# A change to a kernel

A Trainium2 kernel in raw Bass. Each change is traced through the code before it is run; then its result is given, and at the end why.

## The inputs

From the reference program:

~~~python
D_MODEL = 1024
BATCH = 1
SEQ = 256
DEPTH = 1
HEAD_DIM = 64
N_HEADS_NA = 8
N_HEADS_DIL = 8
D_NA = N_HEADS_NA * HEAD_DIM
D_DIL = N_HEADS_DIL * HEAD_DIM
D_MIX = D_NA + D_DIL
GRID_W = 64
NA_ROWS_MAX = 8
NA_COLS = 16
DIL_CONFIGS = ((128, 1), (512, 4), (2048, 16))
Q_BLOCK = 128
PEER_HEADS = 8
PEER_NKEYS = 128
PEER_N = PEER_NKEYS * PEER_NKEYS
PEER_DKEY = 256
PEER_TOPK = 16
PEER_TOKEN_BLOCK = 128
EPS = 1e-6
DEPTH_2 = 2
D_MIX_2 = D_MODEL
GLA_HEADS = 4
GLA_DK = 64
GLA_DV = 128
GLA_WIDTH = GLA_HEADS * GLA_DV
GLA_KEY_WIDTH = GLA_HEADS * GLA_DK
GLA_GATE_RANK = 16
GLA_GATE_TEMP = 16.0
GLA_CHUNK = 64
MLA_HEADS = 4
MLA_NOPE = 128
MLA_ROPE = 64
MLA_QK = MLA_NOPE + MLA_ROPE
MLA_DV = 128
MLA_WIDTH = MLA_HEADS * MLA_DV
MLA_Q_RANK = 256
MLA_KV_RANK = 128
ROPE_THETA = 10000.0
IN_SPLITS = (GLA_KEY_WIDTH, GLA_KEY_WIDTH, GLA_WIDTH, GLA_GATE_RANK, GLA_WIDTH,
             MLA_Q_RANK, MLA_KV_RANK, MLA_ROPE, MLA_WIDTH)
D_IN = sum(IN_SPLITS)
def setup_inputs(seed=0):
    out = dict(first_inputs(seed))
    for name, value in second_inputs(seed + 1).items():
        if name != "x":
            out[name + "_2"] = value
    return out
def setup_inputs(seed=0):
    import zlib
    import numpy as np
    out = dict(_drawn_inputs(seed))
    spreads = {}
    factors = {'norm1_g': 2.939,
     'out_norm_na_g': 3.858,
     'out_norm_dil_g': 3.702,
     'b_gla_gate_2': 8.0,
     'gla_norm_g_2': 4.926,
     'mla_q_norm_g_2': 8.0,
     'mla_kv_norm_g_2': 8.0,
     'q_head_g_2': 8.0,
     'k_head_g_2': 8.0}
    for name, (base, spread) in spreads.items():
        noise = np.random.default_rng([zlib.crc32(name.encode()), seed]).standard_normal(out[name].shape)
        drawn = base * np.exp(spread * noise) if base else spread * noise
        out[name] = __import__('jax').numpy.asarray(drawn.astype(out[name].dtype))
    for name, factor in factors.items():
        out[name] = (out[name] * factor).astype(out[name].dtype)
    return out
~~~

## The kernel

This version passes the check below. Parts that the changes do not touch are left out, as marked.

~~~python
from contextlib import ExitStack
import numpy as np
import concourse.bass as bass
from concourse import mybir
ALU = mybir.AluOpType
ACT = mybir.ActivationFunctionType
F32 = mybir.dt.float32
BF16 = mybir.dt.bfloat16
U32 = mybir.dt.uint32
I32 = mybir.dt.int32
AX = mybir.AxisListType
P = 128
S = 256
NT = S // P
D = 1024
KD = D // P
# ... lines 17 to 19 left out
NH = 16
GRID_W = 64
ROWS = S // GRID_W
RPB_R, RPB_C = 15, 31
PH = 8
NKEY = 128
TOPK = 16
# ... lines 27 to 32 stand in the diff
GH, GDK, GDV, GCH = 4, 64, 128, 64
GATE_TEMP = 16.0
MH, NOPE, ROPE, MDV = 4, 128, 64, 128
QK = NOPE + ROPE
QR, KVR = 256, 128
D_IN = 2512
LR = 16
# ... lines 40 to 43 left out
for _name, _w in (("ident", 128), ("na_window", 512), ("segment", 256), ("same_chunk", 128),
# ... lines 45 to 48 left out
def shape_constants():
# ... lines 50 to 59 left out
    put("na_window", np.where(inside, 0.0, NEG)[::-1].reshape(P, -1))
# ... lines 61 to 73 left out
class Banks:
# ... lines 75 to 80 left out
    def plan(self, name, bank=None):
        if bank is None:
            bank, self.next = self.next, (self.next + 1) % self.width
        self.jobs[name] = (bank, self.uses[bank], self.base is not None)
# ... lines 85 to 93 left out
def front_schedule():
# ... lines 95 to 99 left out
    for h in range(NH + 2):
# ... lines 101 to 122 left out
        if h >= NH:
            out.append(("half", 0, h - NH, 0))
    return out + [("half", 1, t, 0) for t in range(NT)]
def y_schedule():
    out = [("ada", 10), ("oT", 1)]
    for t in range(NT):
        out += [("half", ch, t, 1) for ch in range(2)]
        if t == 0:
            out += [("skT", 0), ("ada", 11)]
    return out
def router_schedule():
    return [("first", 0), ("hT", 1), ("sc", 0, 0), ("first", 1), ("pq", 1, 0), ("pq", 1, 1), ("sc", 0, 1), ("pq", 2, 0)]
def late_router():
    return [[("pq", 2, 1)], [("sc", 0, 2), ("sc", 1, 0), ("sc", 1, 1)], [("pq", 3, 0)], [("sc", 1, 2)],
            [("pq", 3, 1)], [("sc", 0, 3), ("sc", 1, 3)]]
def mla_schedule():
    return [("ms", 0), ("ms", 1), ("cT2", 0), ("mPT", 0), ("ms", 2), ("first half", 0, 0), ("mPT", 1), ("mPV", 0), ("ms", 3),
            ("first half", 1, 0), ("mPT", 2), ("mPV", 1), ("mPT", 3), ("mPV", 2), ("mPV", 3)]
def plan_banks():
# ... lines 142 to 148 left out
    for job in front_schedule():
# ... lines 150 to 165 left out
        elif kind == "half":
            b.plan(("y", i, job[2]))
        elif kind in ("ada", "S", "PT"):
            b.plan(job)
    for job in y_schedule():
# ... lines 171 to 175 left out
        elif job[0] == "skT":
            b.plan(("skT",))
    b.next, b.width = 0, 4
    for g in range(2):
        b.plan(("hT", 0, g))
    for job in router_schedule():
        if job[0] == "hT":
            for g in range(2):
                b.plan(("hT", 1, g), 6 + g)
        else:
            b.plan(job)
    for jobs in late_router():
        for job in jobs:
            b.plan(job)
    for t in range(NT):
        for half in range(2):
            b.plan(("h", t, half), (4 if t == 0 else 0) + half)
            b.plan(("peer", t, half), (6 if t == 0 else 2) + half)
# ... lines 194 to 226 left out
    for kind, *rest in mla_schedule():
# ... lines 228 to 234 left out
        elif kind == "first half":
# ... lines 236 to 245 left out
class Chain:
    def __init__(self, eng, sem):
        self.eng, self.sem, self.n, self.turn = eng, sem, 0, None
# ... lines 249 to 251 left out
    def wait(self):
        self.eng.wait_ge(self.sem, self.n if self.turn is None else self.turn * self.per + self.n)
# ... lines 254 to 261 left out
def program(nc, x, c, ada_w, ada_b, norm1_g, w_in, na_rpb, out_norm_na_g, out_norm_dil_g, w_out, norm2_g,
            peer_wq, peer_subkeys, peer_u, peer_v, final_g, positions_2, norm_g_2, w_in_2, w_gla_gate_up_2,
# ... lines 264 to 266 left out
    with ctx:
        def sb(name, shape, dt=F32):
            return ctx.enter_context(nc.sbuf_tensor(name, shape, dt))
        def sem(name):
            return ctx.enter_context(nc.semaphore(name))
# ... lines 272 to 274 left out
        wring = sb("wring", [P, 4, 4096])
        xrow = sb("xrow", [P, NT, D])
        hrow = sb("hrow", [P, NT, D])
        hT = sb("hT", [P, KD, S])
        modb = sb("modb", [P, 6, D])
        gains = sb("gains", [P, 3, D])
        R = sb("R", [P, 16384])
        vec_rows = sb("vec_rows", [24, P])
# ... lines 283 to 293 stand in the diff
        small = sb("small", [P, 256])
        def region(at, *shape, dt=F32):
            n = int(np.prod(shape))
            v = R[:, at:at + n] if dt == F32 else R[:, at:at + n].bitcast(dt)
            names = "abcd"[:len(shape)]
            return v if len(shape) == 1 else v.rearrange(
                f"p ({' '.join(names)}) -> p {' '.join(names)}", **dict(zip(names[1:], shape[1:])))
# ... lines 301 to 309 left out
        ada_sum = [modb[:, 0, 0:512], modb[:, 0, 512:1024], modb[:, 1, 512:1024]]
        junk1 = modb[:, 1, 0:512].bitcast(BF16)
        bias = region(0, NH, NT, S)
        qkT = region(8192, 16, S)
        vrow = region(12288, NT, D)
        na_raw = [hrow[:, :, :].rearrange("p a b -> p (a b)").rearrange("p (h s) -> p h s", h=8), region(14336, 8, S)]
# ... lines 316 to 325 left out
        best_v = region(10368, 2, TOPK)
        best_j = region(10400, 2, TOPK, dt=U32)
        best_ab = region(10432, 2, 2, TOPK, dt=U32)
        picked = region(10496, 2, 2, TOPK)
        shifted = region(10560, 2, TOPK)
        third_queries = region(10592, KD, 512)
# ... lines 332 to 337 stand in the diff
        ones = gates[:, 0:P]
        M = modb[:, :, :].rearrange("p a b -> p (a b)")
        def mod_region(at, *shape):
            n = int(np.prod(shape))
            names = "abcd"[:len(shape)]
            return M[:, at:at + n].rearrange(
# ... lines 344 to 411 left out
        act_step, dve_step, pool_step = sem("act_step"), sem("dve_step"), sem("pool_step")
# ... lines 413 to 420 left out
        masked_ready = sem("masked_ready")
        exp_ready = sem("exp_ready")
        pv_done = sem("pv_done")
        x_ready = sem("x_ready")
        softmax_shift = sem("softmax_shift")
        gate_exp = sem("gate_exp")
# ... lines 427 to 434 stand in the diff
        diag_ready = sem("diag_ready")
        v_free = sem("v_free")
        exp_gate = sem("exp_gate")
        dve_to_act = sem("dve_to_act")
        dve_to_pe = sem("dve_to_pe")
        m_masked, m_exp, m_pv = sem("m_masked"), sem("m_exp"), sem("m_pv")
# ... lines 441 to 445 left out
        def claim(pe, job, l=None):
            b, n = banks.before(job, l)
            if l is not None or n > 0:
# ... lines 449 to 452 left out
        def await_full(eng, job, l=None):
            b, n = banks.before(job, l)
            eng.wait_ge(bank_full[b], n + 1)
            return bank[b]
        def free(ins, job):
            ins.then_inc(bank_free[banks.jobs[job][0]], 1)
        def drained(eng, job, l=None):
            b, n = banks.before(job, l)
            eng.wait_ge(bank_free[b], n + 1)
        def wait_alone(eng):
            eng.sem_inc(waits_passed, 1)
# ... lines 464 to 468 left out
        for place, job in ([(i, ("ada", i)) for i in range(4)]
                           + [(0, ("qk", 0, 1)), (1, ("qk", 1, 1)), (2, ("ada", 4)), (3, ("v", 2, 1)), (0, ("qk", 3, 1)),
                              (1, ("ada", 5)), (2, ("ada", 6)), (3, ("qk", 4, 1)), (0, ("ada", 7)), (1, ("v", 5, 1)),
                              (2, ("ada", 8)), (3, ("ada", 9)), (0, ("y", 0, 1)), (1, ("y", 1, 1)), (2, ("ada", 10)),
                              (3, ("ada", 11)), (2, ("first", 1)), (3, ("pq", 1, 1))]):
            w = {"ada": ada_w, "qk": w_in, "v": w_in, "y": w_out, "first": peer_wq, "pq": peer_wq}[job[0]]
            chunk = {"ada": lambda: ADA[job[1]], "first": lambda: 0}.get(job[0], lambda: job[1])()
# ... lines 476 to 486 left out
        def landed2(eng, n, l):
# ... lines 488 to 490 left out
            eng.wait_ge(w_landed[s], l * per + 16 * W1_USES[s] + here)
# ... lines 492 to 495 left out
        def _(sp):
            occupant = {}
            for n, (w, a, job, place) in enumerate(W1):
# ... lines 499 to 510 left out
                if job == ("first", 1):
# ... lines 512 to 531 left out
            sp.wait_ge(u_free, NG * GROUP)
            sp.wait_ge(v_free, NG * GROUP - 6)
            for n in range(4):
                if n == 2:
                    sp.wait_ge(v_free, NG * GROUP)
                layer_chunk(n, 0)
            with sp.Fori(0, LAYERS - 1) as l:
# ... lines 539 to 548 left out
            sp.dma_start(out[0, 0:P, :], xrow[:, 0, :]).then_inc(out_done, 16)
            sp.wait_ge(last_half_left, 1)
            sp.dma_start(out[0, P:S, 0:512], xrow[:, 1, 0:512]).then_inc(out_done, 16)
            sp.wait_ge(x_ready, NT * (3 + LAYERS))
            sp.dma_start(out[0, P:S, 512:1024], xrow[:, 1, 512:1024]).then_inc(out_done, 16)
            sp.wait_ge(out_done, 48)
        @block.gpsimd
        def _(pool):
            chain = Chain(pool, pool_step)
            chain.step(pool.memset(minus_half, -0.5))
            chain.link(pool.memset(modb[:, 2:6, :].rearrange("p a b -> p (a b)"), 0.0))
            pool.dma_start(modb[0:1, 2:6, :].rearrange("p a b -> p (a b)"), ada_b[:, 2 * D:6 * D]).then_inc(adab_landed, 16)
# ... lines 561 to 577 left out
            pool.dma_start(skrow[:, :, :], peer_subkeys[0].rearrange("s n d -> n s d")).then_inc(sk_landed, 16)
# ... lines 579 to 581 left out
                             (q_head_g_2, QK), (k_head_g_2, QK)):
                    pool.dma_start(gains2[:, at:at + n], g[l].partition_broadcast(P)).then_inc(gains2_landed, 16)
                    at += n
                pool.dma_start(bgate, b_gla_gate_2[l].rearrange("(a p) -> p a", p=P), allow_slow_non_contiguous=True).then_inc(gains2_landed, 16)
                pool.dma_start(up[0:LR, :, :], w_gla_gate_up_2[l].rearrange("k (a m) -> k a m", a=2)).then_inc(gains2_landed, 16)
            def gather(dst, table, index, landed):
# ... lines 588 to 604 stand in the diff
                    if ahead == 2:
                        pool.wait_ge(ids_ready, 1)
                    if ahead < NG and ahead % GPP == 0:
                        pool.wait_ge(ids_ready, ahead // GPP + 1)
                    for s in range(GROUP):
                        if ahead < NG:
                            u_rows(ahead, s)
                        v_rows(n, s)
            def inverse_rms(n, *norms):
                pool.wait_ge(squares_ready, n)
                wait_alone(pool)
                for sums, _, dim in norms:
                    chain.step(pool.tensor_scalar(sums, sums, 1.0 / dim, EPS, ALU.mult, ALU.add))
# ... lines 618 to 625 left out
            for t in range(NT):
                inverse_rms(3 + t, (ss[:, t:t + 1], rstd[:, t:t + 1], D))
# ... lines 628 to 630 left out
            for s in range(GROUP):
                if s % (GROUP // 2) == 0:
                    await_full(pool, ("y", s // (GROUP // 2), 1))
                u_rows(0, s, first=True)
            for k in range(PIECES):
                piece(k)
            inverse_rms(5, (ss[:, 1:2], rstd[:, 1:2], D))
            def layer(l, last=False):
                inverse_rms(l * 5 + 6, (ss[:, 5:6], rstd[:, 5:6], D))
# ... lines 640 to 642 left out
                if not last:
                    pool.wait_ge(gains2_used, l + 1)
                    load_gains(l + 1)
                    inverse_rms(l * 5 + 10, (ss[:, 4:5], rstd[:, 4:5], D))
# ... lines 647 to 649 left out
        def _(act):
# ... lines 651 to 654 left out
            act.dma_start(xrow[:, :, :], x[0].rearrange("(t p) d -> p t d", p=P)).then_inc(x_landed, 16)
            act.dma_start(vec_rows[0:16, :], ada_b[0, 0:2 * D].rearrange("(k p) -> k p", p=P)).then_inc(vec_landed, 16)
            act.dma_start(vec_rows[16:24, :], norm1_g[0].rearrange("(k p) -> k p", p=P)).then_inc(vec_landed, 16)
            def squares(srcs, cols, junk=junk1):
                for src, i in zip(srcs, cols):
                    w = int(np.prod(src.shape[1:]))
                    chain.link(act.activation(junk[:, 0:w], src, ACT.Square, accum_out=ss[:, i:i + 1]))
                act.sem_inc(squares_ready, 1)
            def rms(srcs, dim, cols, junk=junk1):
                for src, i in zip(srcs, cols):
                    w = int(np.prod(src.shape[1:]))
                    chain.link(act.activation(junk[:, 0:w], src, ACT.Square, accum_out=ss[:, i:i + 1]))
                a, b = cols[0], cols[-1] + 1
                chain.link(act.activation(ss[:, a:b], ss[:, a:b], ACT.Ln, scale=1.0 / dim, bias=eps))
                act.activation(rstd[:, a:b], ss[:, a:b], ACT.Exp, scale=-0.5).then_inc(rstd_ready, 1)
# ... lines 670 to 674 left out
            a, b = CONST["na_window"]
            act.dma_start(na_window[:, :, :].rearrange("p t s -> p (t s)"), shape_const[:, a:b]).then_inc(const_landed, 16)
# ... lines 677 to 679 left out
            rms([xrow[:, t, :] for t in range(NT)], D, [0, 1], junk)
            def evac_T(kind, l=None, tiles=range(NT), groups=range(2)):
                for t in tiles:
                    for g in groups:
                        pb = await_full(act, (kind, t, g), l)
                        free(act.activation(hT[:, 4 * g:4 * g + 4, t * P:(t + 1) * P], quad(pb[:, :]), ACT.Copy), (kind, t, g))
            def ada_out(i):
                n = ADA[i]
                pb = await_full(act, ("ada", i))
                free(act.activation(modb[:, n // 2, (n % 2) * 512:(n % 2 + 1) * 512], pb[:, :], ACT.Copy), ("ada", i))
# ... lines 690 to 708 left out
            def norm_heads(g):
                act.wait_ge(heads_ready, g + 1)
                squares([hrow[:, t, g * 512:(g + 1) * 512] for t in range(NT)], [2 * g, 2 * g + 1])
            def evac_oT(g):
                for t in range(NT):
                    pb = await_full(act, ("oT", t, g))
                    columns = backwards(quad(pb[:, :])) if g == 0 else quad(pb[:, :])
                    free(act.activation(hT[:, 4 * g:4 * g + 4, t * P:(t + 1) * P], columns, ACT.Copy), ("oT", t, g))
# ... lines 717 to 745 left out
            def rows_to_psum(t):
                act.wait_ge(rows_ready, 3 * NT + t + 1)
                for half in range(2):
                    pb = claim(act, ("h", t, half))
                    full(act.activation(pb[:, :], hrow[:, t, half * 512:(half + 1) * 512], ACT.Copy), ("h", t, half))
            for t in range(NT):
                act.wait_ge(x_ready, t + 1)
                squares([xrow[:, t, :]], [t])
                if t == 0:
                    ada_out(11)
                    evac_T("hT", None, [0])
# ... lines 757 to 760 left out
            def gelu(n, b):
                act.wait_ge(u_free, (n + 1) * GROUP)
                act.activation(g8[:, b, :], a8[:, b, :], ACT.Gelu).then_inc(gelu_ready, 1)
            def diagonals(n, b, first=False):
                act.wait_ge(weights_ready, n + 1)
                for s in range(GROUP):
                    if not first:
                        act.wait_ge(v_free, (n - 2) * GROUP + s + 1)
                    act.activation(diag[b][:, s, :], ident, ACT.Copy, scale=w8[:, b, s:s + 1]).then_inc(diag_ready, 1)
# ... lines 770 to 773 left out
            def evac_queries(job):
                pb = await_full(act, job)
                if job[0] == "first":
# ... lines 777 to 781 left out
            def evac_router(job):
                if job[0] == "sc":
# ... lines 784 to 786 left out
            for job in router_schedule():
                if job[0] == "hT":
                    evac_T("hT", None, [1])
                elif job == ("pq", 2, 0):
                    gelu(0, 0)
                    diagonals(0, 0, first=True)
# ... lines 793 to 795 left out
                if job == ("sc", 0, 0):
# ... lines 797 to 799 left out
            def piece(k, first=False, last=False, finish=False, early=None):
                for b in range(GPP):
                    if not (first and b == 0):
                        gelu(k * GPP + b, b % 2)
                        diagonals(k * GPP + b, b % 2, first and b < 2)
                    if early is not None and 0 < GPP * early + b <= len(late_router()):
                        for job in late_router()[GPP * early + b - 1]:
                            evac_router(job)
                    if finish and b == 1:
                        norm_after(0)
                    if finish and b == 2:
                        act.wait_ge(x_ready, NT + 2)
                        rms([xrow[:, 0, :]], D, [4])
                    if b == (1 if first else 0) and not last:
                        exponentials_of_gates(k + 1)
            def norm_after(t):
                act.wait_ge(x_ready, NT + 2 * t + 1)
                if t == 0:
                    rms([xrow[:, t, :]], D, [t])
                else:
                    squares([xrow[:, t, :]], [t])
            piece(0, first=True, early=0)
            piece(1, early=1)
            rows_to_psum(1)
            with act.Fori(2, PIECES // NT) as k:
                piece(k)
            piece(PIECES // NT, finish=True)
            with act.Fori(PIECES // NT + 1, PIECES - 1) as k:
                piece(k)
            piece(PIECES - 1, last=True)
            evac_T("zT", 0, [0])
            norm_after(1)
            def layer(l, last=False):
                act.wait_ge(x_ready, l * NT + NT * 3)
                squares([xrow[:, 1, :]], [5], junk)
# ... lines 835 to 937 left out
                if not last:
                    act.wait_ge(x_ready, l * NT + NT * 3 + 1)
                    squares([xrow[:, 0, :]], [4], junk)
                    evac_T("zT", l + 1, [0])
            with act.Fori(0, LAYERS - 1) as l:
# ... lines 943 to 947 left out
        def _(pe):
            def transpose_tile(kind, t, rows_before, l=None):
                pe.wait_ge(rows_ready, rows_before + t + 1)
                for g in range(2):
                    pb = claim(pe, (kind, t, g), l)
                    for j in range(4):
                        a = (4 * g + j) * P
                        last = pe.transpose(pb[:, j * P:(j + 1) * P], hrow[:, t, a:a + P], ident)
                    full(last, (kind, t, g))
            def tile_products(kind, jobs, w, t, l=None, first=0):
                for g in range(2):
                    drained(pe, (kind, t, g), l)
                for j, job in enumerate(jobs, first):
                    pb = claim(pe, job, l) if t == 0 else bank[banks.jobs[job][0]]
                    for i in range(2):
                        a, o = (2 * j + i) * P, i * S + t * P
                        for k in range(KD):
                            last = pe.matmul(pb[:, o:o + P], w[:, k, a:a + P], hT[:, k, t * P:(t + 1) * P],
# ... lines 966 to 968 left out
            def rows_product(job, w, n, t, l=None, k0=0, wcol=0):
                pb = claim(pe, job, l)
                for k in range(KD):
                    last = pe.matmul(pb[:, 0:n], hT[:, k, t * P:(t + 1) * P], w[:, k, wcol:wcol + n], start=k == 0, stop=k == KD - 1)
                full(last, job)
            def columns_block(job, w, j, i, modulated=False):
                pb = claim(pe, job) if i == 0 else bank[banks.jobs[job][0]]
                a = (2 * j + i) * P
                for k in range(KD):
                    if modulated and i == 0:
                        pe.wait_ge(hT_modulated, k + 1)
                    last = pe.matmul(pb[:, i * S:(i + 1) * S], w[:, k, a:a + P], hT[:, k, :], start=k == 0, stop=k == KD - 1)
# ... lines 981 to 1009 left out
            def output_half(ch, t, half):
                if ch == 0:
                    drained(pe, ("oT", t, half))
                y = ("y", ch, t)
                w = weights1(pe, ("y", ch, 1))
                pb = claim(pe, y) if half == 0 else bank[banks.jobs[y][0]]
                for k in range(4 * half, 4 * half + 4):
                    last = pe.matmul(pb[:, :], hT[:, k, t * P:(t + 1) * P], w[:, k, :], start=k == 0, stop=k == KD - 1)
                if half == 1:
# ... lines 1019 to 1055 left out
            def transpose_heads(g):
                for t in range(NT):
                    pe.wait_ge(rows_ready, NT * (g + 1) + t + 1)
                    pb = claim(pe, ("oT", t, g))
                    for j in range(4):
                        a = (4 * g + j) * P
                        last = pe.transpose(pb[:, j * P:(j + 1) * P], hrow[:, t, a:a + P], ident)
                    full(last, ("oT", t, g))
            for job in front_schedule():
# ... lines 1065 to 1088 left out
                elif kind == "half":
                    output_half(i, job[2], 0)
            def transpose_subkeys():
                pe.wait_ge(sk_landed, 16)
                pb = claim(pe, ("skT",))
                for s in range(2):
                    last = pe.transpose(pb[:, s * P:(s + 1) * P], skrow[:, s, :], ident)
                full(last, ("skT",))
            for job in y_schedule():
# ... lines 1098 to 1101 left out
                elif job[0] == "skT":
# ... lines 1103 to 1105 left out
            def first_queries(t):
                w = weights1(pe, ("first", 1))
                for g in range(2):
                    drained(pe, ("hT", t, g))
                pb = claim(pe, ("first", t))
                for i in range(4):
                    for k in range(KD):
                        last = pe.matmul(pb[:, i * P:(i + 1) * P], w[:, k, i * P:(i + 1) * P], hT[:, k, t * P:(t + 1) * P],
                                         start=k == 0, stop=k == KD - 1)
                full(last, ("first", t))
# ... lines 1116 to 1123 left out
            def score_keys(job):
                _, t, g = job
                drained(pe, ("skT",))
                if g == 0:
                    drained(pe, ("first", t))
# ... lines 1129 to 1132 left out
                for j in range(4):
                    i = 4 * g + j
                    last = pe.matmul(pb[:, j * P:(j + 1) * P], pqT[:, i, t * P:(t + 1) * P], skT[:, i % 2, :],
                                     start=True, stop=True)
                full(last, job)
            def router_step(job):
                if job[0] == "sc":
                    score_keys(job)
                else:
                    queries(job)
            transpose_tile("hT", 0, 3 * NT)
            for job in router_schedule():
                if job[0] == "first":
                    first_queries(job[1])
                elif job[0] == "hT":
# ... lines 1148 to 1160 stand in the diff
            for t in range(NT):
                if t == 0:
                    pe.wait_ge(zeros_set, 1)
                for half in range(2):
                    pb = claim(pe, ("peer", t, half))
                    pe.matmul(pb[:, :], zeros, hrow[:, t, half * 512:(half + 1) * 512], start=True, stop=False,
                              skip_group_check=True)
                if t == 0:
                    for n, jobs in enumerate(late_router()):
# ... lines 1170 to 1178 stand in the diff
                    peer_group(NG - 1, 1, t)
                for half in range(2):
                    pb = bank[banks.jobs[("peer", t, half)][0]]
                    full(pe.matmul(pb[:, :], zeros, hrow[:, t, half * 512:(half + 1) * 512], start=False, stop=True,
                                   skip_group_check=True), ("peer", t, half))
            def layer(l, final):
                def w512(n):
                    return landed2(pe, n, l).rearrange("p (k m) -> p k m", k=KD)
                def rows_part(job, w, n, t, k0, k1, wcol=0):
                    pb = claim(pe, job, l) if k0 == 0 else bank[banks.jobs[job][0]]
                    for k in range(k0, k1):
                        last = pe.matmul(pb[:, 0:n], hT[:, k, t * P:(t + 1) * P], w[:, k, wcol:wcol + n],
# ... lines 1191 to 1294 left out
                def transpose_context(t, g):
                    pb = claim(pe, ("cT2", t, g), l)
                    for j in range(4):
                        a = (4 * g + j) * P
                        last = pe.transpose(pb[:, j * P:(j + 1) * P], hrow[:, t, a:a + P], ident)
                    full(last, ("cT2", t, g))
                def output_part(ch, t, half):
                    if ch == 0:
                        drained(pe, ("cT2", t, half), l)
                    rows_part(("y2", ch, t), w512(6 + ch), 512, t, 4 * half, 4 * half + 4)
                for kind, *rest in mla_schedule():
# ... lines 1306 to 1310 left out
                    elif kind == "first half":
# ... lines 1312 to 1359 left out
        def _(dve):
# ... lines 1361 to 1385 left out
            def unit_rows():
                dve.wait_ge(rstd_ready, 1)
                for t in range(NT):
                    dve.tensor_scalar(hrow[:, t, :], xrow[:, t, :], rstd[:, t:t + 1], None, ALU.mult).then_inc(rows_ready, 1)
# ... lines 1390 to 1421 left out
            for k in range(KD):
                dve.tensor_scalar(hT[:, k, :], hT[:, k, :], gain1[:, k:k + 1], shift1[:, k:k + 1], ALU.mult, ALU.add)\
# ... lines 1424 to 1434 left out
            for s in range(2):
                chain.step(dve.tensor_scalar(turns[:, :, s, :], ang, 1 / (2 * np.pi), 0.25 * (1 - s), ALU.mult, ALU.add))
            chain.wait()
            tf = turns.rearrange("p t s f -> p (t s f)")
            chain.link(dve.tensor_scalar(tf, tf, MAGIC, None, ALU.add))
            chain.link(dve.tensor_scalar(tf, tf, MAGIC, None, ALU.subtract))
            for s in range(2):
                chain.step(dve.scalar_tensor_tensor(rope[:, :, s, :], turns[:, :, s, :], -C1, ang, ALU.mult, ALU.add))
            rf = rope[:, :, :, :].rearrange("p t s f -> p (t s f)")
            chain.wait()
            chain.link(dve.scalar_tensor_tensor(rf, tf, -C2, rf, ALU.mult, ALU.add))
            chain.link(dve.scalar_tensor_tensor(rf, tf, -C3, rf, ALU.mult, ALU.add))
            chain.link(dve.tensor_scalar(rope[:, :, 0, :], rope[:, :, 0, :], np.pi / 2, None, ALU.add))
            PI = float(np.nextafter(np.float32(np.pi), np.float32(0)))
            dve.tensor_scalar(rf, rf, PI, -PI, ALU.min, ALU.max).then_inc(ang_ready, 1)
            def neighbourhood_bias(i):
                qt, part = i // 4, i % 4
                dve.wait_ge(rpb_landed, 16 * ROWS * ROWS)
                chain.step(dve.tensor_tensor(bias[:, 2 * part:2 * part + 2, qt, :], bc(na_window[:, qt, :].unsqueeze(1), 2, S),
                                             na_raw[qt][:, 2 * part:2 * part + 2, :], ALU.subtract))
            def normalize(g):
                dve.wait_ge(exp_ready, 2 * (8 * g + 8))
                chain.link(dve.reciprocal(rinv, rsum[:, :, 8 * g:8 * g + 8]))
                for qt in range(NT):
                    pb = await_full(dve, ("O", g, qt))
                    free(dve.tensor_tensor(hrow[:, qt, g * 512:(g + 1) * 512].rearrange("p (h d) -> p h d", h=8),
# ... lines 1461 to 1465 left out
            def scale_heads(g):
                dve.wait_ge(inv_rms_ready, 1 + g)
                for t in range(NT):
                    a, i = slice(g * 512, (g + 1) * 512), 2 * g + t
                    dve.scalar_tensor_tensor(hrow[:, t, a], hrow[:, t, a], rstd[:, i:i + 1], gains[:, 2, a],
                                             ALU.mult, ALU.mult).then_inc(rows_ready, 1)
            dve.wait_ge(adab_landed, 16)
            for job in front_schedule():
# ... lines 1474 to 1476 left out
                elif kind == "S":
# ... lines 1478 to 1484 left out
                    for qt in range(NT):
                        i = 2 * (h % 2) + qt
                        ins = dve.tensor_tensor_reduce(Tm[:, h % 2, qt, :], pb[:, qt * S:(qt + 1) * S], bias[:, h, qt, :], 1.0, 3e38,
                                                       ALU.add, ALU.min, accmin[:, i:i + 1])
# ... lines 1489 to 1511 left out
            def add_gated(job, gate, ch, t, ready=None):
                pb = await_full(dve, job)
                a = slice(ch * 512, (ch + 1) * 512)
                free(dve.tensor_tensor(ytmp, pb[:, :], modb[:, gate, a], ALU.mult), job)
                drained(dve, job)
                ins = dve.tensor_tensor(xrow[:, t, a], xrow[:, t, a], ytmp, ALU.add)
                if ready is None:
# ... lines 1519 to 1525 left out
            def modulated(t):
                dve.wait_ge(x_ready, t + 1)
                dve.wait_ge(inv_rms_ready, 3 + t)
                chain.link(dve.scalar_tensor_tensor(hrow[:, t, :], xrow[:, t, :], rstd[:, t:t + 1], modb[:, 4, :], ALU.mult, ALU.mult))
                dve.tensor_tensor(hrow[:, t, :], hrow[:, t, :], modb[:, 3, :], ALU.add).then_inc(rows_ready, 1)
            for t in range(NT):
                for ch in range(2):
                    add_gated(("y", ch, t), 2, ch, t, x_ready if ch == 1 else None)
                if t == 0:
                    pb = await_full(dve, ("skT",))
                    free(dve.tensor_copy(skT[:, :, :].rearrange("p a b -> p (a b)"), pb[:, 0:2 * P]), ("skT",))
                modulated(t)
            def steps_done():
                chain.wait()
                if chain.turn is not None:
# ... lines 1541 to 1543 left out
            def choose(k, part, h0=0, h1=2):
# ... lines 1545 to 1553 left out
                elif part == 6:
                    chain.step(dve.tensor_tensor(cand[:, h0:h1, :].rearrange("p h (a b) -> p h a b", a=TOPK),
                                                 bc(top_v[:, h0:h1, 0, :].unsqueeze(3), nh, TOPK, TOPK),
                                                 bc(top_v[:, h0:h1, 1, :].unsqueeze(2), nh, TOPK, TOPK), ALU.add))
# ... lines 1558 to 1586 left out
                elif part == 15:
                    chain.step(dve.tensor_reduce(picked[:, h0:h1, :, :].rearrange("p h s k -> p (h s k)"),
                                                 hits.rearrange("p h k a -> p (h k) a"), AX.X, ALU.add))
                elif part == 16:
                    chain.step(dve.scalar_tensor_tensor(ids[:, here].rearrange("p (h k) -> p h k", h=nh), picked[:, h0:h1, 0, :],
                                                        float(NKEY), picked[:, h0:h1, 1, :], ALU.mult, ALU.add))
                    steps_done()
                    dve.sem_inc(ids_ready if h1 == 2 else first_head_ready, 1)
                else:
                    dve.wait_ge(gate_exp, k + 1)
                    wait_alone(dve)
                    chain.link(dve.tensor_reduce(gsum[:, 0:2], shifted, AX.X, ALU.add))
# ... lines 1599 to 1601 left out
            drained(dve, ("sc", 0, 0))
# ... lines 1603 to 1609 left out
            def h_psum(t):
                b0 = banks.jobs[("h", t, 0)][0]
                return psum[:, b0:b0 + 2, :].rearrange("p a b -> p (a b)")
            def await_rows(t):
                for part in range(2):
                    await_full(dve, ("h", t, part))
# ... lines 1616 to 1624 stand in the diff
                dve.tensor_tensor(w8[:, b, :], g8[:, b, :], gates[:, bass.ds(n * GROUP, GROUP)], ALU.mult).then_inc(weights_ready, 1)
            dve.wait_ge(rows_ready, 4 * NT)
            def piece(k, t, next_piece, first=False, finish=None, awaited=()):
# ... lines 1628 to 1634 stand in the diff
                            i = b * GROUP + s - (GROUP if first else 0)
                            if first and i == 0:
                                drained(dve, ("sc", 0, 1))
                            if 0 <= i < 16:
                                choose(k + 1, i)
                            if i == (15 if first else 16):
# ... lines 1641 to 1643 left out
                        if finish is not None and s in (5, 7):
# ... lines 1645 to 1653 left out
            def final_norm(t):
# ... lines 1655 to 1660 left out
                dve.scalar_tensor_tensor(xrow[:, t, :], xrow[:, t, :], rstd[:, t:t + 1], gains[:, 0, :],
                                         ALU.mult, ALU.mult).then_inc(x_ready, 1)
            def layer_norm(l, t, rms_count, x_count):
                dve.wait_ge(gains2_landed, l * 128 + 128)
                if rms_count is None:
# ... lines 1666 to 1669 left out
                dve.scalar_tensor_tensor(hrow[:, t, :], xrow[:, t, :], rstd[:, 4 + t:5 + t], g_in, ALU.mult, ALU.mult)\
                    .then_inc(rows_ready, 1)
            half = PIECES // NT
            await_rows(0)
            piece(0, 0, True, first=True, awaited=[("sc", 0, 2)])
            piece(1, 0, True, awaited=[("sc", 0, 3)] + [("sc", 1, g) for g in range(4)])
            with dve.Fori(2, half) as k:
                chain.loop(k - 2, 42)
                piece(k, 0, True)
                chain.end_loop(half - 2)
# ... lines 1680 to 1688 left out
            piece(half, 1, True, finish=finish_tile_0)
            with dve.Fori(half + 1, PIECES - 1) as k:
                chain.loop(k - (half + 1), 42)
                piece(k, 1, True)
                chain.end_loop(half - 2)
# ... lines 1694 to 1699 left out
            def layer(l, last=False):
# ... lines 1701 to 1712 left out
                for a in range(2):
                    chain.step(dve.tensor_scalar(log_a[:, a, :], pb[:, a * S:(a + 1) * S], bgate[:, a:a + 1], 0.0, ALU.add, ALU.min))
# ... lines 1715 to 1718 left out
                for a in range(2):
                    chain.step(dve.tensor_tensor_scan(bcum[:, a, :], segment, log_a[:, a, :], 0.0, ALU.mult, ALU.add))
# ... lines 1721 to 1744 left out
                for t in range(NT):
# ... lines 1746 to 1771 left out
                    chain.step(dve.tensor_tensor(kpr[:, t, HR:ROPE], kp[:, 64:96], kp[:, 96:128], ALU.add))
                    chain.wait()
                    chain.step(dve.tensor_tensor(qrr[:, t, :, 0:HR], qp[:, 0, :, :], qp[:, 1, :, :], ALU.subtract))
                    chain.step(dve.tensor_tensor(qrr[:, t, :, HR:ROPE], qp[:, 2, :, :], qp[:, 3, :, :], ALU.add))
# ... lines 1776 to 1790 left out
                for i in (1, 2):
                    pb = await_full(dve, ("U", i), l)
                    for a in range(2):
                        ins = dve.scalar_tensor_tensor(state[:, i, a, :], state[:, i - 1, a, :], e4[:, a, i, GCH - 1:GCH],
                                                       pb[:, a * GDV:(a + 1) * GDV], ALU.mult, ALU.add)
# ... lines 1796 to 1803 left out
                for odd in range(2):
                    pb = await_full(dve, ("go", odd), l)
                    o = hrow[:, :, 0:512].rearrange("p t (a o d) -> p t a o d", a=2, o=2)[:, :, :, odd, :]
# ... lines 1807 to 1810 left out
                for t in range(NT):
                    o = hrow[:, t, 0:512].rearrange("p (h d) -> p h d", h=GH)
                    chain.link(dve.tensor_tensor(o, o, bc(g_gla.unsqueeze(1), GH, GDV), ALU.mult))
                    drained(dve, ("gg", t), l)
                    chain.step(dve.tensor_tensor(hrow[:, t, 0:512], hrow[:, t, 0:512], silu_g[:, t, :], ALU.mult))
# ... lines 1816 to 1818 left out
                for kind, h, *_ in mla_schedule():
                    if kind == "ms":
# ... lines 1821 to 1824 left out
                        for qt in range(NT):
                            a, n = (0, P) if qt == 0 else (P, S)
                            i = 2 * (h % 2) + qt
                            ins = dve.tensor_tensor_reduce(mT[:, h % 2, a:a + n], pb[:, a:a + n], causal[:, a:a + n], -QK ** -0.5, 3e38,
                                                           ALU.add, ALU.min, accmin[:, i:i + 1])
# ... lines 1830 to 1887 left out
~~~

## The check

Each version is built for the chip and then run in the instruction-level simulator with its race detector on. The run must end, and the outputs must be finite and agree with the reference within bounds. A version can fail by a data race, a semaphore race, a deadlock, NaN or inf, wrong values, a read of memory that it has not written, or a refusal by the build. The simulator fills memory that was never written with NaN and refuses most reads of bytes that still belong to an earlier tile.

## Change 1, to the kernel above

~~~diff
--- before.py
+++ after.py
@@ -27,6 +27,7 @@
 SLOTS = PH * TOPK
 GROUP = 8
 NG = NT * SLOTS // GROUP
+DEEP = 8
 PIECES = NT * PH // 2
 GPP = NG // PIECES
 LAYERS = 2
@@ -283,11 +284,13 @@
         vec = sb("vec", [P, 24])
         gain1 = sb("gain1", [P, KD])
         shift1 = sb("shift1", [P, KD])
-        na_window = sb("na_window", [P, NT, S])
+        early = sb("early", [P, D])
+        last_row = sb("last_row", [P, D])
         pT = sb("pT", [P, 2, 512])
         const = sb("const", [P, NCONST - NT * S])
-        skrow = sb("skrow", [P, 2, P])
-        skT = sb("skT", [P, 2, P])
+        na_window = early[:, 0:512].rearrange("p (t s) -> p t s", t=NT)
+        skrow = early[:, 512:768].rearrange("p (s d) -> p s d", s=2)
+        skT = early[:, 768:1024].rearrange("p (s d) -> p s d", s=2)
         ids = sb("ids", [P, NT * SLOTS], U32)
         gates = sb("gates", [P, NT * SLOTS])
         rope = sb("rope", [P, NT, 2, ROPE // 2])
@@ -332,6 +335,25 @@
         ytmp = region(14688, 512)
         urow = wring[:, 0:2, :].rearrange("p a (b d) -> p (a b) d", d=D)
         vgat = wring[:, 2:4, :].rearrange("p a (b d) -> p (a b) d", d=D)
+        third_rows = region(10592, 4, D)
+        fourth_row = hT[:, :, :].rearrange("p a b -> p (a b)").rearrange("p (r d) -> p r d", d=D)
+        second_u = [third_rows[:, s, :] for s in range(4)] + [modb[:, s, :] for s in range(4)]
+        second_v = [region(0, 4, D)[:, s, :] for s in range(4)] + [fourth_row[:, s, :] for s in range(2)] + [early[:, :], last_row[:, :]]
+        def second(n, b):
+            return b % 2 == 0 and (not isinstance(n, int) or n >= DEEP)
+        def u_place(n, b, s):
+            return second_u[s] if second(n, b) else urow[:, s, :]
+        def v_place(n, b, s):
+            return second_v[s] if second(n, b) else vgat[:, s, :]
+        def rows_landed(eng, sems, n, b, s, pair=None):
+            if pair is None:
+                pair = n // 2
+            if second(n, b):
+                eng.wait_ge(sems[GROUP + s], pair * 16 - 16 * (DEEP // 2 - 1))
+            elif isinstance(n, int) and n < DEEP:
+                eng.wait_ge(sems[s], 16 * (n + 1))
+            else:
+                eng.wait_ge(sems[s], pair * 16 + 16 * (DEEP // 2 + 1))
         diag = [modb[:, 4, :].rearrange("p (s m) -> p s m", m=P), region(15200, GROUP, P)]
         fourth_queries = modb[:, 0:4, :].rearrange("p a b -> p (a b)").rearrange("p (k m) -> p k m", k=KD)
         zeros = pT[:, 0, 0:P]
@@ -427,8 +449,8 @@
         ids_ready = sem("ids_ready")
         first_head_ready = sem("first_head_ready")
         queries_landed = {2: sem("third_queries_landed"), 3: sem("fourth_queries_landed")}
-        u_landed = [sem(f"u_landed{i}") for i in range(GROUP)]
-        v_landed = [sem(f"v_landed{i}") for i in range(GROUP)]
+        u_landed = [sem(f"u_landed{i}") for i in range(2 * GROUP)]
+        v_landed = [sem(f"v_landed{i}") for i in range(2 * GROUP)]
         u_free = sem("u_free")
         gelu_ready = sem("gelu_ready")
         weights_ready = sem("weights_ready")
@@ -588,17 +610,20 @@
                 wait_alone(pool)
                 pool.indirect_dma_start(dst, None, table, bass.IndirectOffsetOnAxis(index, 0)).then_inc(landed, 16)
             def u_rows(n, s, first=False):
-                if not first:
-                    pool.wait_ge(u_free, (n - 1) * GROUP + s + 1)
+                if n == DEEP:
+                    if s == 0:
+                        await_full(pool, ("sc", 1, 3))
+                elif not first:
+                    pool.wait_ge(u_free, (n - (1 if n < DEEP else 2)) * GROUP + s + 1)
                 i = n * GROUP + s
-                gather(urow[:, s, :], peer_u[0], ids[:, i:i + 1], u_landed[s])
+                gather(u_place(n, n, s), peer_u[0], ids[:, i:i + 1], u_landed[s + GROUP * second(n, n)])
             def v_rows(n, s):
-                if n > 0:
-                    pool.wait_ge(v_free, (n - 1) * GROUP + s + 1)
-                elif s % (GROUP // 2) == 0:
+                if 0 < n < DEEP or n > DEEP:
+                    pool.wait_ge(v_free, (n - (1 if n < DEEP else 2)) * GROUP + s + 1)
+                elif n == 0 and s % (GROUP // 2) == 0:
                     await_full(pool, ("first", 1) if s == 0 else ("pq", 1, 1))
                 i = n * GROUP + s
-                gather(vgat[:, s, :], peer_v[0], ids[:, i:i + 1], v_landed[s])
+                gather(v_place(n, n, s), peer_v[0], ids[:, i:i + 1], v_landed[s + GROUP * second(n, n)])
             def piece(k):
                 for n in range(k * GPP, (k + 1) * GPP):
                     ahead = n + 1
@@ -1148,13 +1173,13 @@
                     transpose_tile("hT", 1, 3 * NT)
                 else:
                     router_step(job)
-            def peer_group(n, b, t):
+            def peer_group(n, b, t, pair=None):
                 pb = [bank[banks.jobs[("peer", t, half)][0]] for half in range(2)]
                 for s in range(GROUP):
-                    pe.wait_ge(v_landed[s], 16 * (n + 1) if isinstance(n, int) else n * 16 + 16)
+                    rows_landed(pe, v_landed, n, b, s, pair)
                     pe.wait_ge(diag_ready, n * GROUP + s + 1)
                     for half in range(2):
-                        last = pe.matmul(pb[half][:, :], diag[b][:, s, :], vgat[:, s, half * 512:(half + 1) * 512],
+                        last = pe.matmul(pb[half][:, :], diag[b][:, s, :], v_place(n, b, s)[:, half * 512:(half + 1) * 512],
                                          start=False, stop=False, skip_group_check=True)
                     last.then_inc(v_free, 1)
             pe.wait_ge(ids_ready, 1)
@@ -1170,9 +1195,11 @@
                         peer_group(n, n % 2, t)
                         for job in jobs:
                             router_step(job)
-                with pe.Fori(max(t * NG // 4, len(late_router()) // 2), (t + 1) * NG // 4 - t) as m:
+                    for n in range(len(late_router()), DEEP):
+                        peer_group(n, n % 2, t)
+                with pe.Fori(max(t * NG // 4, DEEP // 2), (t + 1) * NG // 4 - t) as m:
                     for b in range(2):
-                        peer_group(m * 2 + b, b, t)
+                        peer_group(m * 2 + b, b, t, m)
                 if t == 1:
                     peer_group(NG - 2, 0, t)
                     transpose_tile("zT", 0, 4 * NT, 0)
@@ -1616,9 +1643,10 @@
             def release_rows(t):
                 for part in range(2):
                     dve.sem_inc(bank_free[banks.jobs[("h", t, part)][0]], 1)
-            def product(n, b, s, t):
-                dve.wait_ge(u_landed[s], n * 16 + 16)
-                dve.tensor_tensor_reduce(urow[:, s, :], urow[:, s, :], h_psum(t), 1.0, 0.0, ALU.mult, ALU.add,
+            def product(n, b, s, t, pair):
+                rows_landed(dve, u_landed, n, b, s, pair)
+                row = u_place(n, b, s)
+                dve.tensor_tensor_reduce(row, row, h_psum(t), 1.0, 0.0, ALU.mult, ALU.add,
                                          a8[:, b, s:s + 1]).then_inc(u_free, 1)
             def weights(n, b):
                 dve.wait_ge(gelu_ready, n + 1)
@@ -1628,7 +1656,7 @@
                 for b in range(GPP):
                     n = k * GPP + b
                     for s in range(GROUP):
-                        product(n, b % 2, s, t)
+                        product(n, b % 2, s, t, k * (GPP // 2) + b // 2)
                         if s == (0 if first and b == 1 else 1) and not (first and b == 0):
                             weights(n - 1, (b + 1) % 2)
                         if next_piece:
~~~

### Trace

1. The hunks in order.
   - `DEEP = 8` is added.
   - `na_window`, `skrow` and `skT` become views of a new `early` [P,1024], and `last_row` [P,1024] is new.
   - `second_u` covers R 10592..14687 plus `modb[:, 0:4, :]`. `second_v` covers R 0..4095, `hT`, `early` and `last_row`. Helpers `second`, `u_place`, `v_place`, `rows_landed` are added.
   - `u_landed` and `v_landed` grow from 8 to 16 semaphores each.
   - The Pool gathers choose place, wait and semaphore by group.
   - `peer_group` gets a `pair`. PE unrolls groups 6 and 7 and starts its loop at `DEEP // 2`.
   - DVE `product` and its call get a `pair`.

2. Constants: NG = 2·128/8 = 32, PIECES = 8, GPP = 4. Groups 0..7 use `urow`/`vgat`. From 8 on, even groups use the second set and odd groups the first.

3. Do the landing counts agree? The first set receives groups 0..7, then 9, 11, ..., 31.
   - Group 5 waits 16·6 = 96, the sixth arrival.
   - Group 9 has pair 4: 64 + 16·5 = 144, the ninth arrival.
   - Group 31 has pair 15: 240 + 80 = 320 = 20·16, and 8 + 12 = 20 arrivals.
   - Second set: group 8 waits 64 − 48 = 16. Group 30 waits 240 − 48 = 192 = 12·16, with 12 arrivals.

   Each place has its own semaphore, and a reuse waits for the consumer, so no two in-flight gathers fill one count. The counts close.

4. Is `pair` right on DVE? `k * (GPP // 2) + b // 2` gives for k = 2: b = 0,1 → 4 and b = 2,3 → 5, matching n = 8,9 and 10,11. For k = 7, b = 3 it gives 15. Pieces 0 and 1 are called with integers, so n < 8 takes the integer branch. Piece 4 is an integer with n = 16, `second(16, 0)` true. Symbolic n starts at 8, where the non-integer branch is correct.

5. PE coverage. `late_router()` has 6 entries, so groups 0..5 run there, 6 and 7 in the added loop, then m = 4..7 gives 8..15. For t = 1, m = 8..14 gives 16..29, then 30 and 31 separately. Every group is met once, in order.

6. Pool reuse waits. `u_rows(9, s)` waits 7·8 + s + 1, the product of group 7 on the same `urow`. `u_rows(10, s)` waits 8·8 + s + 1, the product of group 8 on the same second place. `v_rows(9, s)` waits group 7 on PE. Does `v_rows(8, s)`, which has no wait, begin too early? In piece 1 (n = 7), `u_rows(8, 0)` already did `await_full(pool, ("sc", 1, 3))`, and Pool issues later gathers after it.

7. What does `sc 1,3` prove? PE ends its router work with it: `("pq", 3, 1)`, then `sc 0,3` and `sc 1,3`. The Trainium skill's tensor-engine page says matmuls complete in program order. So reads of `hT`, of the third and fourth query weights, of `pqT` and of `skT` have finished. `hT` is 8·256 = 2048 words, exactly two rows. `skT` sits at `early` 768..1023 and its last reader is that same `sc`. The definitions between R 0 and 4095 are partly left out, so that share is not decided here.

8. Early views. `na_window` is 512 words, `skrow` 256, `skT` 256: disjoint and filling 1024. Their writers keep the same names: the ACT DMA, the Pool DMA, and the DVE copy from PSUM. `last_row` is first written by `v_rows(8, 7)` before PE reads it. The allocations change by 2048 − 1024 = 1024 words, 4 KiB per partition. The total cannot be formed from the printed lines.

9. Late use of `hT`: `evac_T("zT", 0, [0])` writes it on ACT. PE issues `peer_group(NG - 2, 0, t)`, the last even group, before `transpose_tile("zT", ...)`. ACT waits for the transpose's full bank, so PE's reads of `fourth_row` are complete. This closes.

10. Who else touches `modb[:, 0:4, :]` after group 8? `diag[0]` is `modb[:, 4, :]`, outside it. But `junk1 = modb[:, 1, 0:512].bitcast(BF16)` lies inside `modb[:, 1, :]`, which is `second_u[5]`. `junk1` is the default of both `squares` and `rms`, and each writes `junk[:, 0:w]`. With w = 1024 bf16 elements, that is all 512 words, the first half of row place 5.

11. When is it written? ACT's `piece(PIECES // NT, finish=True)` is piece 4. At b = 1 it calls `norm_after(0)`, which does `rms([xrow[:, t, :]], D, [t])` with no junk argument. At b = 2 it calls `rms([xrow[:, 0, :]], D, [4])`, again on `junk1`. The later call in `layer` passes `junk` explicitly; these do not.

12. Is the b = 1 write ordered with group 18's gather into place 5?
    - ACT is past `gelu(17, 1)`, hence u_free ≥ 144, past `diagonals(17, 1)`, and waits x_ready ≥ 3.
    - Pool's `u_rows(18, 5)` waits u_free ≥ 16·8 + 6 = 134. Its earlier `v_rows(17, s)` wait only for group 15 on PE.
    - Nothing on Pool waits for ACT's Square, and ACT waits for neither `u_landed[13]` nor group 18's product.

    The DMA into `modb[:, 1, :]` and the ACT write can be in flight together.

13. Could an unseen point where `finish_tile_0` raises x_ready order them? If x_ready comes before `product(18, 0, 5, 1)`, the gather of 18 is not ordered before ACT's write. If it comes after, the next writer is `u_rows(20, 5)`. That needs u_free ≥ 18·8 + 6 = 150, given by that same product, and `ids_ready` ≥ 6. DVE gives the latter around b = 2, s = 0 of piece 4, and neither needs ACT's Square. Either position leaves one gather unordered, and the b = 2 write adds a second exposure.

14. A value consequence also exists: if Square lands between gather and product, half of row 5 becomes squares read as fp32 pairs. `norm_after(1)` also uses `junk1`, but `gelu(31, 1)` waits u_free ≥ 256, after the last read of `second_u`, so that one closes.

15. Weighing: counts, loop ranges, and the changes of use of `hT`, `early` and the query weights close on printed waits. The `junk1` overlap does not close for either position of the x_ready increment, and the race detector sees it without values needing to differ. Wrong values would come only behind it. The forecast is a data race on `modb[:, 1, 0:512]` between ACT's scratch output and Pool's row gathers in piece 4.

Verdict before the run: it fails with a data race (chance of passing: 6 in 100).

### Result

The version failed with a data race.

~~~text
RaceCondition: Single-core race (core 0)
WRITE(modb) without proper synchronization with prior op WRITE(modb) that updates u_landed13 to 96, but this WRITE only waited on u_landed13 >= 80. The prior op is SDMA packets on SWDGE queue 0 (qPoolDynamic) engines 0,1,2,3,4,5,6,7,8,9,10,11,12,13,14,15 (#321 on engine 0).
Prior Instruction I-1661 :  PL DMACopy out=[dt.float32@modb_set+1024:[[6144, 128], [1, 1024]]] in=[dt.float32@in_peer_u_set:[[1024, 16384], [1, 1024]], dt.uint32@ids_set+149:[[256, 128], [1, 1]], R[Pool_last_index_1659]] queue=qPoolDynamic mode=Copy oob_is_err=True cce_op=AluOpType.bypass single_packet=False ant_dge_precooked=False  update:S[u_landed13]+=16
Current Instruction I-3445 : ACT Activation wait:S[x_ready]>=3 out=[dt.bfloat16@modb_set+2048:[[12288, 128], [1, 1024]], dt.float32@small_set+16:[[256, 128], [1, 1]]] in=[dt.float32@xrow_set:[[2048, 128], [1, 1024]], 0, 1, 0] func=ActivationFunctionType.Square  update:S[act_step]++1
~~~

## Trying a fix

Steps 10 to 12 found this: `ids_set+149` is group 18, place 5, whose gather raises `u_landed13` to 96; ACT's Square, waiting for `x_ready` 3, is ordered only after 80. Both tile 0 `rms` calls need scratch outside `second_u`; the dead `hrow[:, 0, 0:512]` serves.

~~~diff
--- before.py
+++ after.py
@@ -835,5 +835,5 @@
                     if finish and b == 2:
                         act.wait_ge(x_ready, NT + 2)
-                        rms([xrow[:, 0, :]], D, [4])
+                        rms([xrow[:, 0, :]], D, [4], hrow[:, 0, 0:512].bitcast(BF16))
                     if b == (1 if first else 0) and not last:
                         exponentials_of_gates(k + 1)
@@ -841,5 +841,5 @@
                 act.wait_ge(x_ready, NT + 2 * t + 1)
                 if t == 0:
-                    rms([xrow[:, t, :]], D, [t])
+                    rms([xrow[:, t, :]], D, [t], hrow[:, 0, 0:512].bitcast(BF16))
                 else:
                     squares([xrow[:, t, :]], [t])
~~~

PE's closing tile 0 matmuls, the last readers of `hrow[:, 0, :]`, likely precede `x_ready` 3 through `add_gated`. `layer_norm` overwrites that row likely after `rstd_ready`, which follows both Squares. No space or count changes. `norm_after(1)` keeps `junk1`, free by then. The remaining risk is a left-out use of `hrow` or of the second rows' storage after piece 4, so a pass is likely but not sure. Chance of passing: 77 in 100.

The patched version passed the check.

The run confirms that the two new scratch arguments together cure the fault in the simulator; the patched version was not run on a chip. Neither hunk was tested alone, so the b = 2 one is not proven necessary. `DEEP`, every row place and every wait stay. That `hrow[:, 0, :]` is dead there rests partly on left-out lines. `zT` transposes read it later, after `layer_norm`. `norm_after(1)` keeps `junk1`, behind `gelu(31, 1)`.

## Why change 1 failed

The deciding rule is that two writes to the same bytes that nothing else orders need a wait, or a chain of waits, between them, even when one writes a result nobody reads; the message names the two writes.

In the passing kernel `urow` lay in `wring`, and no row gather wrote `modb`, so the default scratch of `rms` met no gather in flight.

A chip could be harmed (not run): the Trainium skill's architecture page calls unsynchronised concurrent access a real hazard. A Square between landing and product puts squares into half of a u row.

The trace in hindsight. The forecast was right, and by the true cause. Steps 10 to 12 decided it. Recounted, 134, 144 and 150 hold, as do the landing counts 144, 320 and 192. The message meets the first case of step 13: had DVE raised x_ready to 3 after group 18's product at place 5, the Square would have been ordered after 96. The second case was not run. The second exposure, at b = 2, was not reported; the patched version moves that scratch too. Step 7 left R 0 to 4095 undecided and step 8 the space total; the failing run reached simulation, so space sufficed, and the patched version passed with the second rows still in that share of R.

To carry over. When a change turns an old buffer into a DMA destination, list every alias and default argument through which those bytes are still read or written, such as an activation's discarded output, and find the wait or chain of waits that orders each against the DMA.
